# A change to a kernel

A Trainium2 kernel in raw Bass. Each change is traced through the code before it is run; then its result is given, and at the end why.

## The inputs

From the reference program:

~~~python
D_MODEL = 1024
BATCH = 1
SEQ = 1024
DEPTH = 1
N_HEADS = 8
HEAD_DIM = 64
ATT_WIDTH = N_HEADS * HEAD_DIM
PATTERNS = ((128, 1), (512, 4), (2048, 16))
SSM_GROUPS = 16
SSM_GROUP_CH = 16
SSM_WIDTH = SSM_GROUPS * SSM_GROUP_CH
SSM_STATE = 64
D_FF = 2048
CONV_W = 3
IN_WIDTH = 3 * ATT_WIDTH + SSM_WIDTH + 2 * D_MODEL
EPS = 1e-6
NEG_INF = -1e30
CHUNK = 128
A_GROUPS = 8
A_WIDTH = 512
A_HEAD = A_WIDTH // A_GROUPS
B_WIDTH = 512
CONV_WIDTH = 3
C_WIDTH = 512
POOL_WINDOWS = (2, 4, 8, 16)
C_GROUP = C_WIDTH // len(POOL_WINDOWS)
IN_TOTAL = 3 * A_WIDTH + 4 * B_WIDTH + 2 * C_WIDTH + 3 * D_MODEL
RMS_EPS = 1e-6
LN_EPS = 1e-5
_first_inputs = second_inputs
_narrow_inputs = second_inputs
_drawn_inputs = setup_inputs
def setup_inputs(seed=0):
    out = dict(first_inputs(seed))
    for name, value in second_inputs(seed + 1).items():
        if name != "x":
            out[name + "_2"] = value
    return out
def setup_inputs(seed=0):
    import zlib
    import numpy as np
    out = dict(_drawn_inputs(seed))
    spreads = {}
    factors = {'g_mix': 8.0,
     'b_gate': 8.0,
     'a_re': 64.0,
     'a_im': 46.8,
     'log_dt': 55.544,
     'b_re': 64.0,
     'b_im': 57.88,
     'c_re': 64.0,
     'c_im': 58.752,
     'b_glu': 8.0,
     'g_ffn': 5.034,
     'b_conv': 7.328}
    for name, (base, spread) in spreads.items():
        noise = np.random.default_rng([zlib.crc32(name.encode()), seed]).standard_normal(out[name].shape)
        drawn = base * np.exp(spread * noise) if base else spread * noise
        out[name] = __import__('jax').numpy.asarray(drawn.astype(out[name].dtype))
    for name, factor in factors.items():
        out[name] = (out[name] * factor).astype(out[name].dtype)
    return out
~~~

## The kernel

This version passes the check below. Parts that the changes do not touch are left out, as marked.

~~~python
from contextlib import ExitStack, contextmanager
import numpy as np
import concourse.bass as bass
from concourse import mybir
ACT = mybir.ActivationFunctionType
ALU = mybir.AluOpType
F32 = mybir.dt.float32
F32R = mybir.dt.float32r
P = 128
T = 1024
D = 1024
KD = D // P
HALF = 512
NB = 256
HEADS, HD = 8, 64
ATT = HEADS * HD
KA = ATT // P
SSM = 256
# ... lines 19 to 26 stand in the diff
K2 = W2 // P
QB = T // P
WINDOWS = (2, 4, 8, 16)
RMS_EPS, LN_EPS = 1e-6, 1e-5
TWO_PI_PARTS = (6.28125, 4058 / 2**21, 2 * np.pi - 6.28125 - 4058 / 2**21)
ROUND = 1.5 * 2**23
MASKED = -1e30
N_US, N_GATE, N_QKV, N_PROJ, N_OUT, N_FFN = 0, 1, 9, 15, 19, 23
# ... lines 35 to 40 stand in the diff
              conv_b_2=4)
ROWS_B = dict(w_conv=48, g_final=8, norm_g_2=8, conv_w_2=12, pool_scale_2=4)
def places(rows):
    at, out = 0, {}
    for name, n in rows.items():
        out[name] = at
# ... lines 47 to 54 stand in the diff
    def __call__(self, ins):
        ins.then_inc(self.sem, 1)
# ... lines 57 to 59 left out
    def loop(self, trips, per):
        start = self.base + self.n
        with self.eng.Fori(0, trips) as i:
            self.base, self.n = i * per + start, 0
            yield i
            assert self.n == per, (self.n, per)
        self.base, self.n = start + trips * per, 0
def constants():
    p, x = np.arange(P)[:, None], np.arange(T)[None, :]
    delta = p + (T - P) - x
    count = ((delta >= 0) & (delta <= 128)).astype(np.float64)
# ... lines 71 to 87 stand in the diff
    ctx = ExitStack()
    with ctx:
        base = -(-nc.sbuf_base // 32) * 32
        kib = 1024
        def at(name, shape, offset, dt=F32):
            return nc.alloc_sbuf_tensor_at(name, shape, dt, offset=base + offset)
# ... lines 94 to 101 left out
        CONST = 144 * kib
        spot = [CONST]
        def keep(name, shape, dt=F32):
            n = int(np.prod(shape[1:])) * 4
            t = at(name, shape, spot[0], dt)
            spot[0] += -(-n // 32) * 32
            return t
        ident = keep("ident", [P, P])
        ones = keep("ones", [P, P])
        cols_a = keep("cols_a", [P, P])
        cols_b = keep("cols_b", [P, P])
        mod = keep("mod", [P, 48])
        eps_rms = keep("eps_rms", [P, 1])
# ... lines 115 to 131 stand in the diff
        ln_g = keep("ln_g", [P, W2])
        ln_b = keep("ln_b", [P, W2])
        bs_row = keep("bs_row", [P, K2, P])
        w_pool = keep("w_pool", [P, 4, P])
        inv = keep("inv", [P, 4, 16])
        bn = keep("bn", [P, QB, 6])
        bn_mv = keep("bn_mv", [P, QB, 2])
        ln_rstd = keep("ln_rstd", [P, QB])
# ... lines 140 to 146 stand in the diff
        h_t = at("h_t", [P, KD, T], 160 * kib)
        ada_w = at("ada_w", [P, N_ADA_EARLY, KD, NB], 0)
# ... lines 149 to 155 left out
        nrm = at("nrm", [P, 2, T], 104 * kib)
# ... lines 157 to 169 stand in the diff
        k_ll = at("k_ll", [P, 2, T], 16 * kib, F32R)
# ... lines 171 to 173 left out
        bias = at("bias", [P, 2, T], 52 * kib)
# ... lines 175 to 181 left out
        ys_h = at("ys_h", [P, 2, T], 168 * kib, F32R)
        ys_l = at("ys_l", [P, 2, T], 176 * kib, F32R)
# ... lines 184 to 201 left out
        tiles = [(hh, qb) for hh in range(2) for long in range(QB - 1, QB // 2 - 1, -1) for qb in (long, QB - 1 - long)]
        NT = len(tiles)
        STAGED = 7
        ps = ctx.enter_context(nc.psum_tensor("ps", [P, 4, T], F32))
# ... lines 206 to 215 stand in the diff
            ah_ready a_ready xb_read bc_read bz_read bg_read bp_ready bh_ready b_ready xc_read pooled
            pool_done cz_read cp_ready ch_ready sa_ready pa_read sb_ready pb_read mb_ready sc_ready pc_read
            mc_ready m2_high m2_ready s5_in dt_ready lrdt_ready angle_ready turn_ready mod2_ready passed
# ... lines 219 to 223 left out
        gate_out, gate_back = pair("gate_out"), pair("gate_back")
        h_back, x2_back, row_out = pair("h_back"), pair("x2_back"), pair("row_out")
        ada0_in, x2_out = pair("ada0_in", N_ADA_EARLY // 2), pair("x2_out")
        at_a, n_a = places(ROWS_A)
        at_b, n_b = places(ROWS_B)
        assert n_a == P
        def col_a(name, j=0, n=1):
            return cols_a[:, at_a[name] + j:at_a[name] + j + n]
# ... lines 232 to 236 left out
        def slot(i):
            return ps[:, i, :]
# ... lines 239 to 261 left out
                sp.sem_inc(s["passed"], 1)
# ... lines 263 to 280 left out
                    sp.sem_inc(s["passed"], 1)
# ... lines 282 to 323 left out
                        sp.sem_inc(s["passed"], 1)
# ... lines 325 to 385 left out
            def split(n, k, landed, before=None, kc=KD, landed_ssm=None, place=None):
                src = raw[:, k] if place is None else place
                pool.wait_ge(w_in_[k], landed)
                if landed_ssm:
                    pool.wait_ge(ws_in[k], landed_ssm)
                if before is not None:
                    pool.wait_ge(s["gemm"], before)
                pool.sem_inc(s["passed"], 1)
                for half, done in enumerate((s["w_half"], s["w_split"])):
                    c = slice(half * kc // 2, (half + 1) * kc // 2)
                    nc.gpsimd.tensor_scalar(w_h[:, k, c, :], src[:, c, :], 1.0, None, ALU.mult).then_inc(s["w_high"], 1)
                    pool.wait_ge(s["w_high"], 2 * n + half + 1)
                    nc.gpsimd.tensor_tensor(w_l[:, k, c, :], src[:, c, :],
                                            w_h[:, k, c, :].bitcast(F32), ALU.subtract).then_inc(done, 1)
# ... lines 400 to 411 left out
            stage_step = Steps(pool, s["staged"])
# ... lines 413 to 451 left out
        def _(pe):
# ... lines 453 to 465 left out
            def product_pair(slots, k, kc, high, low, ready, base=0):
                for c in range(kc):
                    pe.wait_ge(ready, base + (c + 1))
                    for cg in range(2):
                        for th in range(2):
                            tok = slice(HALF * th, HALF * th + HALF)
                            for p, (w, x) in enumerate(((w_h, high), (w_h, low), (w_l, high))):
                                last = nc.tensor.matmul(slot(slots[cg])[:, tok], w[:, k, c, P * cg:P * cg + P], x[:, c, tok],
                                                        start=(c == 0 and p == 0), stop=(c == kc - 1 and p == 2),
                                                        skip_group_check=True)
                        if c == kc - 1:
                            last.then_inc(s["gemm"], 1)
            def rows_chunk(dst, k, t0, t, c):
                tok = slice((t0 + t) * P, (t0 + t + 1) * P)
                for p, (w, x) in enumerate(((w_h, act_h), (w_h, act_l), (w_l, act_h))):
                    last = nc.tensor.matmul(dst[:, NB * t:NB * t + NB], x[:, c, tok], w[:, k, c, :],
                                            start=(c == 0 and p == 0), stop=(c == KD - 1 and p == 2),
                                            skip_group_check=True)
                return last
            def product_rows(dst, k, t0):
                for t in range(4):
                    for c in range(KD):
                        last = rows_chunk(dst, k, t0, t, c)
# ... lines 489 to 536 stand in the diff
            nc.tensor.transpose(slot(0)[:, P:P + n_b], rows[0:n_b, 1, :], ident[0:n_b, 0:n_b]).then_inc(s["colt"], 1)
# ... lines 538 to 571 left out
            def ada_columns(i):
# ... lines 573 to 576 left out
                for b in (2 * i, 2 * i + 1):
                    dst = slot(2)[:, 2 * b:2 * b + 2]
# ... lines 579 to 591 left out
            for i in range(SUMMED, N_ADA_EARLY // 2):
# ... lines 593 to 613 stand in the diff
                    split_done(2 * i + N_QKV + b)
                    for cg in range(2):
                        if b:
                            pe.wait_ge(s["qkv_read"], AHEAD + 4 * i + cg + 1)
                        else:
                            pe.wait_ge(s["qkv_read"], AHEAD + 4 * i)
                        product(slot(cg), 1 - b, cg, KD, act_h, act_l).then_inc(s["gemm"], 1)
            for b in range(2):
                split_done(N_QKV + 4 + b)
                for h in range(2):
                    pe.wait_ge(s["qkv_read"], AHEAD + 8 + 2 * b + h - 1)
                    product_rows(slot(h), 1 - b, 4 * h).then_inc(s["gemm"], 1)
            pe.wait_ge(s["yg_ready"], 2)
            for o in range(2):
                for th in range(2):
                    tok = slice(HALF * th, HALF * th + HALF)
# ... lines 630 to 832 left out
            for p in range(2):
# ... lines 834 to 841 left out
                for cg in range(2):
                    c = 2 * p + cg
                    pe.wait_ge(s["pooled"], c + 1)
                    for th in range(2):
                        tok = slice(HALF * th, HALF * th + HALF)
# ... lines 847 to 858 left out
            pe.wait_ge(s["y_ready"], AHEAD + KD)
            for t in range(QB):
                if t >= 4:
                    pe.wait_ge(s["orow"], t - 3)
                for c in range(KD):
                    last = nc.tensor.transpose(slot(t % 4)[:, P * c:P * c + P], y_t[:, c, P * t:P * t + P], ident[:])
                last.then_inc(s["otr2"], 1)
        @block.scalar
# ... lines 867 to 878 stand in the diff
                                  a["log_dt"][0].rearrange("(t g) -> g t", g=2)[g].partition_broadcast(NSTATE))\
                       .then_inc(s["s5_in"], 16)
            act.dma_start(w_glu[:], a["w_glu"][0].rearrange("(k p) n -> p k n", p=P)).then_inc(s["s5_in"], 16)
            act.wait_ge(s["colt_read"], 1)
            A.activation(c_act[:], col_a("c", 0, KD), ACT.Silu).then_inc(s["c_ready"], 1)
# ... lines 884 to 890 stand in the diff
            def squares(k, ready, ahead=0):
                for c in range(KD):
                    if k == 0:
                        act.wait_ge(s["tr"], c + 1)
                        A.activation(h_t[:, c, :], slot(c % 4), ACT.Copy).then_inc(s["h_ready"], 1)
# ... lines 896 to 921 left out
            act.wait_ge(s["h_out"], 16)
# ... lines 923 to 961 stand in the diff
                    act.wait_ge(s["gemm"], 2 * i + units_before(N_QKV) + b + 1)
                    A.activation(qk[:, bass.ds(2 * i + b, 1), :].rearrange("p a n -> p (a n)"), slot(b), ACT.Copy)\
                     .then_inc(s["qkv_read"], 1)
            for b in range(2):
                for h in range(2):
                    act.wait_ge(s["gemm"], units_before(N_QKV + 4 + b) + h + 1)
                    A.activation(v_tok[:, 4 * h:4 * h + 4, NB * b:NB * b + NB],
                                 slot(h).rearrange("p (t n) -> p t n", t=4), ACT.Copy).then_inc(s["qkv_read"], 1)
            act.wait_ge(s["qkv_read"], AHEAD + 12)
# ... lines 971 to 1010 left out
            act.wait_ge(s["staged"], 4 * STAGED - 4)
            act.dma_start(proj_raw[:, 0:KA, :], weights("w_proj_att", slice(0, NB), k=KA)).then_inc(w_in_[1], 16)
            act.dma_start(proj_raw[:, KA:KA + 2, :], weights("w_proj_ssm", slice(0, NB), k=2)).then_inc(ws_in[1], 16)
            heads(HEADS // 2 - 1, True)
# ... lines 1015 to 1021 stand in the diff
                A.activation(in2_h[:, c, :], slot(c), ACT.Copy).then_inc(s["oh_ready"], 1)
            with act.Fori(0, 2) as i:
# ... lines 1024 to 1031 left out
            with act.Fori(0, 4) as q:
                for p in range(2):
                    for cg in range(2):
# ... lines 1035 to 1040 left out
                        A.activation(conv[:, cg, :], slot(cg), ACT.Identity,
                                     scale=cols_b[:, bass.ds(4 * q + (at_b["w_conv"] + c), 1)],
# ... lines 1043 to 1151 left out
        def _(dve):
# ... lines 1153 to 1158 left out
            ldt, dt, lrdt, ang, abr, abi, nr, den_, rcp, fr, fi, t0, t1 = (par[:, i, :] for i in range(13))
# ... lines 1160 to 1170 left out
                step(v.scalar_tensor_tensor(rest, turns, -part, rest, ALU.mult, ALU.add))
            step(v.tensor_scalar(rest, rest, 3.1415925, -3.1415925, ALU.min, ALU.max))
# ... lines 1173 to 1181 stand in the diff
            step(v.tensor_tensor(den_, den_, t0, ALU.add))
            step(v.reciprocal(rcp, den_))
            for dst, x, y, op in ((fr, nr, abi, ALU.add), (fi, abi, nr, ALU.subtract)):
# ... lines 1185 to 1224 left out
            def norm(nu, g, shift, rstd):
# ... lines 1226 to 1230 left out
                for c in range(KD):
                    dve.wait_ge(s["hi_ready"], KD * nu + c + 1)
                    high = act_h[:, c, :].bitcast(F32)
                    if shift is None:
                        ins = v.tensor_tensor(act_l[:, c, :], nrm[:, c % 2, :], high, ALU.subtract)
                    else:
                        ins = v.scalar_tensor_tensor(act_l[:, c, :], nrm[:, c % 2, :], shift(c), high, ALU.add, ALU.subtract)
# ... lines 1238 to 1249 left out
            dve.wait_ge(s["mod_ready"], 1)
# ... lines 1251 to 1328 stand in the diff
                                            log8[:, keys], ALU.mult, ALU.add))
            def smallest(p, t):
                e, qb = tiles[t % NT]
                n = (qb + 1) * P
                dve.wait_ge(s["s_ready"], NT * p + t + 1)
                if t >= 3:
                    if t % 2:
                        dve.wait_ge(s["pt0"], AHEAD + NT * p + t - 3)
                    else:
                        dve.wait_ge(s["pt1"], QB * p + (t - 4) // 2 + 1)
                dve.sem_inc(s["passed"], 1)
# ... lines 1340 to 1387 left out
            for o in range(2):
                dve.wait_ge(s["sig_ready"], 2)
                v.tensor_tensor(yg[:, o, :], yg[:, o, :], gate_st[:, o, :], ALU.mult).then_inc(s["y_gated"], 1)
# ... lines 1391 to 1397 left out
            v.scalar_tensor_tensor(gain[:, 1], mod[:, 4 * KD:5 * KD], 1.0, col_a("g_ffn", 0, KD), ALU.add, ALU.mult)\
# ... lines 1399 to 1405 stand in the diff
            dve.wait_ge(s["ys_ready"], 2)
            with step.loop(2, 4) as i:
                for b in range(2):
                    for cg in range(2):
                        c = 2 * b + cg
                        dve.wait_ge(gate_back[cg], 64 * i + 32 * (b + 1))
                        dve.wait_ge(s["gemm"], 8 * i + units_before(N_PROJ) + 4 * b + 2 * cg + 2)
                        step(v.tensor_tensor(mix[:, 0, :], slot(2 * cg), gate_in[:, cg, 0, :], ALU.mult))
                        v.tensor_tensor(mix[:, 1, :], slot(2 * cg + 1), gate_in[:, cg, 1, :], ALU.mult)\
                         .then_inc(s["proj_read"], 1)
# ... lines 1416 to 1616 left out
                v.tensor_tensor(br[:, cg, :], br[:, cg, :], slot(2 + cg), ALU.mult).then_inc(s["pc_read"], 1)
                dve.wait_ge(s["pc_read"], AHEAD + c + 1)
                v.tensor_tensor(merged[:, c, :], merged[:, c, :], br[:, cg, :], ALU.add).then_inc(s["mc_ready"], 1)
# ... lines 1620 to 1624 left out
                v.tensor_tensor(y_t[:, c, :], y_t[:, c, :], slot(c % 4), ALU.add).then_inc(s["y_ready"], 1)
# ... lines 1626 to 1645 left out
~~~

## The check

Each version is built for the chip and then run in the instruction-level simulator with its race detector on. The run must end, and the outputs must be finite and agree with the reference within bounds. A version can fail by a data race, a semaphore race, a deadlock, NaN or inf, wrong values, a read of memory that it has not written, or a refusal by the build. The simulator fills memory that was never written with NaN and refuses most reads of bytes that still belong to an earlier tile. The race detector takes semaphore waits and drains, with what follows from them, as order. Queue order serves between TensorE's matmuls and transposes, except in the row-tile case below; on another engine it does not order a compute instruction's write after an earlier compute instruction's read, whatever the distance. It also counts as data races, when nothing orders them, two engines on one PSUM bank and 32-partition quadrant, reads included; two matmuls from different row tiles of one tiling mode into one bank and quadrant; and two Pool instructions in which different Q7 cores both read or both write the same 16 partitions, the cores being counted from each operand's start partition. A wait on an engine's compute instruction covers its earlier compute instructions. Most reads of SBUF or PSUM bytes last written under another tensor's name are refused, padding included.

## Change 1, to the kernel above

~~~diff
--- before.py
+++ after.py
@@ -19,8 +19,9 @@
 GROUPS, GCH, NSTATE = 16, 16, 64
 STILES = GROUPS * NSTATE // P
 LOGT = 10
-LOGS = 6
-SHORT = 2**LOGS
+CHUNK = 8
+NCH = T // CHUNK
+LOGC = 3
 FF = 2048
 CONV = 3
 W2 = 512
@@ -35,6 +36,9 @@
 N_V2, N_A, N_GA, N_B, N_GB, N_C, N_GC, N_WO, N_END = 55, 57, 61, 69, 77, 85, 89, 97, 101
 N_ADA_EARLY, N_ADA = 8, 24
 SUMMED = 2
+S5_PE = dict(cct_done=1, drive_done=2, taps_done=4, bu_ready=5, local_done=7, y_done=8)
+S5_DVE = dict(zeros_ready=1, krylov_ready=2, ct_ready=4, read_out_ready=5, bu_read=6, x_ready=8, y_read=9)
+S5_ACT = dict(drive_ready=1, taps_ready=3, yc_ready=4)
 def units_before(n):
     return 2 * n if n <= N_PROJ else 30 + 4 * (n - N_PROJ) if n <= N_OUT else 2 * n + 8
 ROWS_A = dict(b_ada=48, g_mix=8, b_gate=16, g_ffn=8, b_conv=16, c=8, a_re=8, a_im=8, d_skip=2, b_glu=2,
@@ -47,8 +51,8 @@
         at += n
     return out, at
 AHEAD = 1
-RAISED = """gate_read bu_read qkv_read o_ready proj_read out_read down_read y_ready pv f_ready pa_read
-    pb_read pc_read mb_ready mc_ready bct_done y_done sa_ready sb_ready sc_ready pt0 sm_ready""".split()
+RAISED = """gate_read qkv_read o_ready proj_read out_read down_read y_ready pv f_ready pa_read
+    pb_read pc_read mb_ready mc_ready sa_ready sb_ready sc_ready pt0 sm_ready""".split()
 class Steps:
     def __init__(self, eng, sem):
         self.eng, self.sem, self.base, self.n = eng, sem, 0, 0
@@ -71,17 +75,11 @@
     count += (delta >= 0) & (delta <= 512) & (delta % 4 == 0)
     count += (delta >= 0) & (delta <= 2048) & (delta % 16 == 0)
     log8 = np.where(count > 0, 8 * np.log(np.maximum(count, 1)), MASKED)
-    ch, st = np.arange(P)[None, None, :], np.arange(P)[:, None, None]
-    k = np.arange(4)[None, :, None]
-    mask_b = (ch // GCH == 2 * k + st // NSTATE)
-    mask_c = mask_b.transpose(2, 1, 0)
     inv = np.stack([1.0 / np.minimum(np.arange(1, 17), w) for w in WINDOWS])
     return dict(
         k_ident=np.eye(P, dtype=np.float32),
         k_delta=np.ascontiguousarray(delta, np.float32),
         k_log8=np.ascontiguousarray(log8, np.float32),
-        k_mask_b=np.ascontiguousarray(mask_b, np.float32),
-        k_mask_c=np.ascontiguousarray(mask_c, np.float32),
         k_inv=np.ascontiguousarray(np.broadcast_to(inv[None], (P, 4, 16)), np.float32),
     )
 def build(nc, a, out):
@@ -115,17 +113,15 @@
         gain = keep("gain", [P, 2, KD])
         c_act = keep("c_act", [P, KD])
         late = spot[0]
-        mask_b = keep("mask_b", [P, 4, P])
-        mask_c = keep("mask_c", [P, 4, P])
         bb = keep("bb", [P, 2, STILES, GCH])
-        cc = keep("cc", [P, 2, 2, NSTATE])
-        mag = keep("mag", [P, STILES])
+        cc = keep("cc", [P, 2, 2, 2, NSTATE])
+        ct = keep("ct", [P, 3, STILES, GCH])
+        mag = keep("mag", [P, STILES, LOGC + 1])
         turn = keep("turn", [P, 2, STILES, LOGT])
-        cur = keep("cur", [P, 2, 4, LOGT])
-        cmag = keep("cmag", [P, 4])
-        bct_place = spot[0]
-        bct = keep("bct", [P, 2, 4, P])
+        step_turn = keep("step_turn", [P, 2, STILES, LOGC + 1])
+        power = keep("power", [P, 2, STILES, CHUNK + 1])
         w_glu = keep("w_glu", [P, 2, SSM])
+        prep = keep("prep", [P, 4, STILES, LOGT])
         assert spot[0] <= 160 * kib, spot[0] / kib
         spot[0] = late
         wst = keep("wst", [P, 8, P])
@@ -140,7 +136,6 @@
         assert spot[0] <= 160 * kib, spot[0] / kib
         x_tok = at("x_tok", [P, QB, D], 96 * kib)
         rows = at("rows", [P, 2, P], 200 * kib)
-        prep = at("prep", [P, 4, STILES, LOGT], bct_place)
         b_in = at("b_in", [P, 2, STILES, GCH], 201 * kib)
         prep2 = at("prep2", [P, STILES, GCH], 202 * kib + 512)
         par = at("par", [P, 13, STILES], 202 * kib)
@@ -157,13 +152,20 @@
         rstd2 = at("rstd2", [P, 2, T], 112 * kib)
         qk = at("qk", [P, 2 * KA, T], 96 * kib)
         s5 = at("s5", [P, 8, T], 96 * kib)
-        turns0 = at("turns0", [P, 2, STILES, SHORT], 203 * kib)
-        part0 = at("part0", [P, 2, 2, STILES, SHORT // 2], 96 * kib)
+        part0 = at("part0", [P, 2, 2, STILES, NCH // 2], 104 * kib)
+        u_c = at("u_c", [P, GROUPS, NCH], 120 * kib)
+        krylov = at("krylov", [P, 2, STILES, CHUNK, GCH], 168 * kib)
+        drive = at("drive", [P, STILES, 2, P], 176 * kib)
+        read_out = at("read_out", [P, 2, STILES, CHUNK, GCH], 168 * kib)
+        y_c = at("y_c", [P, GROUPS, NCH], 176 * kib)
+        toep = at("toep", [P, GROUPS, P], 160 * kib)
+        taps_s = at("taps_s", [P, GROUPS, GCH], 200 * kib)
+        zeros = at("zeros", [P, 2, (CHUNK - 1) * GCH], 201 * kib)
+        decay = at("decay", [P, STILES, NCH], 203 * kib)
         yg = at("yg", [P, 2, T], 160 * kib)
         v_tok = at("v_tok", [P, QB, ATT], 168 * kib)
         us = at("us", [P, 2, T], 184 * kib)
         gate_st = at("gate_st", [P, 2, T], 192 * kib)
-        bc = at("bc", [P, 4, P], 200 * kib)
         o_tok = at("o_tok", [P, QB, ATT], 184 * kib)
         q2 = at("q2", [P, 2, T], 0, F32R)
         k_hh = at("k_hh", [P, 2, T], 8 * kib, F32R)
@@ -206,10 +208,12 @@
         gates_d = nc.dram_tensor("gates_scratch", [2 * KD, P, T], F32).ap()
         h_d = nc.dram_tensor("h_scratch", [KD, P, T], F32).ap()
         x2_d = nc.dram_tensor("x2_scratch", [KD, P, T], F32).ap()
+        us_d = nc.dram_tensor("us_scratch", [2, P, T], F32).ap()
+        ys_d = nc.dram_tensor("ys_scratch", [2, P, T], F32).ap()
+        taps_d = nc.dram_tensor("taps_scratch", [GROUPS, GCH, 2 * CHUNK - 1, GCH], F32).ap()
         names = """vec_in const_in x_in late_in attn_in g_row_in dve act colt colt_read c_ready consts_ready tr
             h_ready h_out ada_done mod_ready mod_read sq_ready sq_used std_ready rstd_ready t_ready hi_ready
-            u_ready w_high w_half w_split gemm us_ready gate_read bc_ready bct_done bct_copied bu_ready bu_read
-            x_ready y_done y_read yg_ready qkv_read glu_done sig_ready ys_ready staged s_ready sm_ready
+            u_ready w_high w_half w_split gemm us_ready gate_read s5_pe s5_dve s5_act s5_store u_in s5_load yg_ready qkv_read glu_done sig_ready ys_ready staged s_ready sm_ready
             p_ready pt0 pt1 ptc0 ptc1 pv o_ready otr oh_ready ot_ready ysh proj_read mix_ready mh_ready
             merged_ready out_read acc_ready silu_ready a_read v_read fh_ready f_ready down_read x2_ready
             sums_ready ada_summed gate_half ada_row row_copied ptshort k0_ready ms2_ready diag_ready rstd2_ready wst_done wst_ready wst_masked v2_read vn_ready au_read sg_done sg_read az_read ap_ready
@@ -489,48 +493,65 @@
                 return last
             def split_done(n):
                 pe.wait_ge(s["w_split"], n + 1)
-            def gate_unit(ch, t, cg):
+            def gate_unit(j):
+                t, cg = j // 2, j % 2
                 if cg == 0:
-                    split_done(4 * ch + N_GATE + t)
-                j = 2 * t + cg
+                    split_done(N_GATE + t)
                 for th in range(2):
-                    if j:
-                        pe.wait_ge(s["gate_read"], AHEAD + 16 * ch + 2 * j + th - 1)
-                    else:
-                        pe.wait_ge(s["gate_read"], AHEAD + 16 * ch)
+                    pe.wait_ge(s["gate_read"], AHEAD + (2 * j + th - 1 if j else 0))
                     product_half(slot(0), (N_GATE + t) % 2, cg, KD, act_h, act_l, th)\
                         .then_inc(s["gemm"] if th else s["gate_half"], 1)
-            def s5_matrices(ch, t):
-                pe.wait_ge(s["bc_ready"], 4 * ch + t + 1)
-                if t:
-                    pe.wait_ge(s["bu_read"], AHEAD + 8 * ch + 2 * t - 1)
-                else:
-                    pe.wait_ge(s["bu_read"], AHEAD + 8 * ch)
-                for m in range(4):
-                    last = nc.tensor.transpose(slot(1)[:, P * m:P * m + P], bc[:, m, :], ident[:])
-                last.then_inc(s["bct_done"], 1)
-            def s5_in(ch, t):
-                pe.wait_ge(s["bct_copied"], 4 * ch + t + 1)
-                if t:
-                    pe.wait_ge(s["bu_read"], AHEAD + 8 * ch + 2 * t)
+            def group_rows(g):
+                return slice(NSTATE * (g % 2), NSTATE * (g % 2) + NSTATE)
+            def s5_columns():
                 for m in range(2):
-                    for th in range(2):
-                        tok = HALF * th
-                        last = nc.tensor.matmul(slot(1 + m)[:, tok:tok + HALF], bct[:, t % 2, m, :],
-                                                us[:, bass.ds(ch, 1), tok:tok + HALF].rearrange("p a n -> p (a n)"),
-                                                start=True, stop=True)
-                    last.then_inc(s["bu_ready"], 1)
-            def s5_out(ch, t):
-                pe.wait_ge(s["x_ready"], 4 * ch + t + 1)
-                if t == 0:
-                    pe.wait_ge(s["y_read"], ch)
-                for th in range(2):
-                    tok = slice(HALF * th, HALF * th + HALF)
+                    for h in range(2):
+                        last = nc.tensor.transpose(slot(3)[:, P * (2 * m + h):P * (2 * m + h) + P],
+                                                   cc[:, m, h].rearrange("p a n -> p (a n)"), ident[:])
+                last.then_inc(s["s5_pe"], 1)
+            def s5_matrices():
+                pe.wait_ge(s["s5_dve"], S5_DVE["krylov_ready"] + 1)
+                for j in range(STILES):
                     for m in range(2):
-                        last = nc.tensor.matmul(slot(3)[:, tok], bct[:, t % 2, 2 + m, :], s5[:, 6 + m, tok],
-                                                start=(t == 0 and m == 0), stop=(t == 3 and m == 1),
-                                                skip_group_check=True)
-                last.then_inc(s["y_done"], 1)
+                        last = nc.tensor.transpose(slot(1 + j // 4)[:, P * (2 * (j % 4) + m):P * (2 * (j % 4) + m) + P],
+                                                   krylov[:, m, j].rearrange("p t c -> p (t c)"), ident[:])
+                    if j % 4 == 3:
+                        last.then_inc(s["s5_pe"], 1)
+                pe.wait_ge(s["s5_dve"], S5_DVE["ct_ready"])
+                for g in range(GROUPS):
+                    for m in range(2):
+                        last = nc.tensor.matmul(slot(3)[:, HALF * (g % 2) + GCH * (g // 2):HALF * (g % 2) + GCH * (g // 2 + 1)],
+                                                krylov[group_rows(g), m, g // 2].rearrange("p t c -> p (t c)"),
+                                                ct[group_rows(g), 2 * m, g // 2, :], start=(m == 0), stop=(m == 1))
+                last.then_inc(s["s5_pe"], 1)
+            def s5_in():
+                pe.wait_ge(s["s5_act"], S5_ACT["drive_ready"] + 1)
+                pe.wait_ge(s["u_in"], 16 * CHUNK)
+                for m in range(2):
+                    for g in range(GROUPS):
+                        j = g // 2
+                        last = nc.tensor.matmul(slot(1 + m)[group_rows(g), NCH * j:NCH * j + NCH],
+                                                drive[:, j, m, group_rows(g)], u_c[:, g, :], start=True, stop=True)
+                    last.then_inc(s["s5_pe"], 1)
+            def s5_local():
+                pe.wait_ge(s["s5_load"], 16 * CHUNK)
+                pe.wait_ge(s["s5_dve"], S5_DVE["bu_read"] + 1)
+                for g in range(GROUPS):
+                    last = nc.tensor.matmul(slot(1 + g % 2)[:, NCH * (g // 2):NCH * (g // 2) + NCH], toep[:, g, :], u_c[:, g, :],
+                                            start=(g // 2 % 4 == 0), stop=False, skip_group_check=True)
+                last.then_inc(s["s5_pe"], 1)
+            def s5_out():
+                pe.wait_ge(s["s5_dve"], S5_DVE["read_out_ready"])
+                pe.wait_ge(s["s5_dve"], S5_DVE["x_ready"])
+                for g in range(GROUPS):
+                    j = g // 2
+                    for m in range(2):
+                        last = nc.tensor.matmul(slot(1 + g % 2)[:, NCH * j:NCH * j + NCH],
+                                                read_out[group_rows(g), m, j].rearrange("p t c -> p (t c)"),
+                                                s5[group_rows(g), 6 + m, NCH * j:NCH * j + NCH],
+                                                start=False, stop=(m == 1), skip_group_check=True)
+                    if g >= GROUPS - 2:
+                        last.then_inc(s["s5_pe"], 1)
             pe.wait_ge(s["vec_in"], 16 * (len(ROWS_A) + len(ROWS_B)))
             pe.wait_ge(s["const_in"], 16)
             nc.tensor.transpose(slot(0)[:, 0:P], rows[:, 0, :], ident[:])
@@ -593,21 +614,15 @@
                 ada_columns(i)
             split_done(0)
             product_pair((0, 1), 0, KD, act_h, act_l, s["u_ready"])
+            pe.wait_ge(s["s5_in"], 16 * 9)
+            s5_columns()
             pe.wait_ge(s["us_ready"], 2)
             pe.wait_ge(s["mod_read"], 1)
-            with pe.Fori(0, 2) as ch:
-                s5_matrices(ch, 0)
-                s5_in(ch, 0)
-                for t in range(4):
-                    gate_unit(ch, t, 0)
-                    if t:
-                        s5_out(ch, t - 1)
-                    if t < 3:
-                        s5_matrices(ch, t + 1)
-                    gate_unit(ch, t, 1)
-                    if t < 3:
-                        s5_in(ch, t + 1)
-                s5_out(ch, 3)
+            between = {3: s5_matrices, 5: s5_in, 7: s5_local, 9: s5_out}
+            for j in range(2 * KD):
+                gate_unit(j)
+                if j in between:
+                    between[j]()
             pe.wait_ge(s["gate_read"], AHEAD + 4 * KD)
             with pe.Fori(0, 2) as i:
                 for b in range(2):
@@ -867,12 +882,12 @@
         def _(act):
             A = nc.scalar
             step = Steps(act, s["act"])
-            act.dma_start(mask_b[:], a["k_mask_b"]).then_inc(s["s5_in"], 16)
-            act.dma_start(mask_c[:], a["k_mask_c"]).then_inc(s["s5_in"], 16)
             for m, name in enumerate(("b_re", "b_im")):
                 act.dma_start(b_in[:, m], a[name][0].rearrange("(t g) n c -> (g n) t c", g=2)).then_inc(s["s5_in"], 16)
             for m, name in enumerate(("c_re", "c_im")):
-                act.dma_start(cc[:, m], a[name][0].rearrange("(h g) c n -> (g c) h n", h=2)).then_inc(s["s5_in"], 16)
+                for copy in range(2):
+                    act.dma_start(cc[:, m, :, copy, :], a[name][0].rearrange("(h g) c n -> (g c) h n", h=2))\
+                       .then_inc(s["s5_in"], 16)
             with nc.allow_non_contiguous_dma(reason="sixteen time steps, one value for each state"):
                 for g in range(2):
                     act.dma_start(par[NSTATE * g:NSTATE * g + NSTATE, 0, :],
@@ -884,7 +899,8 @@
             act.wait_ge(s["s5_in"], 16 * 9)
             A.activation(par[:, 1, :], par[:, 0, :], ACT.Exp).then_inc(s["dt_ready"], 1)
             act.wait_ge(s["lrdt_ready"], 1)
-            step(A.activation(mag[:], par[:, 2, :], ACT.Exp))
+            for i in range(LOGC + 1):
+                step(A.activation(mag[:, :, i], par[:, 2, :], ACT.Exp, scale=float(2**i)))
             act.wait_ge(s["angle_ready"], 1)
             step(A.activation(turn[:, 0], prep[:, 3, :, :], ACT.Sin))
             A.activation(turn[:, 1], prep[:, 2, :, :], ACT.Sin).then_inc(s["turn_ready"], 1)
@@ -923,39 +939,75 @@
             act.wait_ge(s["u_ready"], KD)
             for cg in range(2):
                 act.wait_ge(s["gemm"], cg + 1)
-                A.activation(us[:, cg, :], slot(cg), ACT.Copy).then_inc(s["us_ready"], 1)
-            def gate(ch, j):
+                A.activation(us[:, cg, :].rearrange("p (t k) -> p k t", t=CHUNK),
+                             slot(cg).rearrange("p (k t) -> p k t", t=CHUNK), ACT.Copy).then_inc(s["us_ready"], 1)
+            for cg in range(2):
+                act.wait_ge(s["us_ready"], cg + 1)
+                act.dma_start(us_d[cg], us[:, cg, :]).then_inc(s["s5_store"], 16)
+            def gate(j):
                 k = j % 2
                 if j >= 2:
-                    act.wait_ge(gate_out[k], AHEAD + 64 * ch + 16 * (j // 2))
-                else:
-                    act.wait_ge(gate_out[k], AHEAD + 64 * ch)
+                    act.wait_ge(gate_out[k], AHEAD + 16 * (j // 2))
                 for th in range(2):
                     tok = slice(HALF * th, HALF * th + HALF)
                     if th:
-                        act.wait_ge(s["gemm"], 8 * ch + units_before(N_GATE) + j + 1)
+                        act.wait_ge(s["gemm"], units_before(N_GATE) + j + 1)
                     else:
-                        act.wait_ge(s["gate_half"], 8 * ch + j + 1)
-                    act.sem_inc(s["passed"], 1)
+                        act.wait_ge(s["gate_half"], j + 1)
                     A.activation(gate_st[:, k, tok], slot(0)[:, tok], ACT.Sigmoid,
-                                 bias=cols_a[:, bass.ds(8 * ch + (at_a["b_gate"] + j), 1)]).then_inc(s["gate_read"], 1)
-                act.wait_ge(s["gate_read"], AHEAD + 16 * ch + 2 * j + 2)
-                act.dma_start(gates_d[bass.ds(8 * ch + j, 1)].rearrange("a p t -> p (a t)"), gate_st[:, k, :])\
-                   .then_inc(gate_out[k], 16)
-            def matrices(ch, t):
-                act.wait_ge(s["bct_done"], AHEAD + 4 * ch + t + 1)
-                A.activation(bct[:, t % 2].rearrange("p m n -> p (m n)"), slot(1)[:, 0:4 * P], ACT.Copy)\
-                 .then_inc(s["bct_copied"], 1)
-            with act.Fori(0, 2) as ch:
-                matrices(ch, 0)
-                for t in range(4):
-                    gate(ch, 2 * t)
-                    if t < 3:
-                        matrices(ch, t + 1)
-                    gate(ch, 2 * t + 1)
-                act.wait_ge(s["y_read"], ch + 1)
-                y = yg[:, bass.ds(ch, 1), :].rearrange("p a n -> p (a n)")
-                A.activation(y, y, ACT.Gelu_apprx_tanh).then_inc(s["yg_ready"], 1)
+                                 bias=col_a("b_gate", j)).then_inc(s["gate_read"], 1)
+                act.wait_ge(s["gate_read"], AHEAD + 2 * j + 2)
+                act.dma_start(gates_d[j], gate_st[:, k, :]).then_inc(gate_out[k], 16)
+            def chunks_back():
+                act.wait_ge(s["s5_store"], 32)
+                for i in range(CHUNK):
+                    act.dma_start(u_c[GCH * i:GCH * i + GCH, :, :],
+                                  us_d.rearrange("h (g c) (t k) -> t c (h g) k", c=GCH, t=CHUNK)[CHUNK - 1 - i])\
+                       .then_inc(s["u_in"], 16)
+            def matrices():
+                for i in range(2):
+                    act.wait_ge(s["s5_pe"], S5_PE["drive_done"] + i)
+                    A.activation(drive[:, 4 * i:4 * i + 4].rearrange("p j m n -> p (j m n)"), slot(1 + i), ACT.Copy)\
+                     .then_inc(s["s5_act"], 1)
+                act.wait_ge(s["s5_pe"], S5_PE["taps_done"])
+                A.activation(taps_s[:].rearrange("p (j g) c -> p g j c", g=2),
+                             slot(3).rearrange("p (g j c) -> p g j c", g=2, c=GCH)[:, :, 0:STILES, :], ACT.Copy)\
+                 .then_inc(s["s5_act"], 1)
+                act.wait_ge(s["s5_dve"], S5_DVE["zeros_ready"])
+                act.dma_start(taps_d[:, :, 0:CHUNK - 1, :].rearrange("(a g) c q e -> (g c) a (q e)", a=2), zeros[:])\
+                   .then_inc(s["s5_store"], 16)
+                act.wait_ge(s["s5_act"], S5_ACT["taps_ready"])
+                for i in range(CHUNK):
+                    act.dma_start(taps_d.rearrange("g c q e -> q c g e")[CHUNK - 1 + i],
+                                  taps_s[GCH * i:GCH * i + GCH, :, :]).then_inc(s["s5_store"], 16)
+            def toeplitz():
+                act.wait_ge(s["s5_store"], 16 * (3 + CHUNK))
+                for i in range(CHUNK):
+                    act.dma_start(toep[GCH * i:GCH * i + GCH, :, :],
+                                  taps_d.rearrange("g c q e -> c g (q e)")[:, :, GCH * i:GCH * i + P])\
+                       .then_inc(s["s5_load"], 16)
+            def chunks_out():
+                for i in range(2):
+                    act.wait_ge(s["s5_pe"], S5_PE["y_done"] + i)
+                    A.activation(y_c[:].rearrange("p (j g) k -> p g j k", g=2)[:, i],
+                                 slot(1 + i).rearrange("p (j k) -> p j k", j=STILES), ACT.Copy)\
+                     .then_inc(s["s5_act"], 1)
+                act.wait_ge(s["s5_act"], S5_ACT["yc_ready"] + 1)
+                for i in range(CHUNK):
+                    act.dma_start(ys_d.rearrange("h (g c) (t k) -> t c (h g) k", c=GCH, t=CHUNK)[i],
+                                  y_c[GCH * i:GCH * i + GCH, :, :]).then_inc(s["s5_store"], 16)
+            def outputs_back():
+                act.wait_ge(s["s5_store"], 16 * (3 + 2 * CHUNK))
+                for h in range(2):
+                    act.dma_start(yg[:, h, :], ys_d[h]).then_inc(s["s5_load"], 16)
+            behind = {1: chunks_back, 4: matrices, 5: toeplitz, 10: chunks_out, 12: outputs_back}
+            for j in range(2 * KD):
+                gate(j)
+                if j in behind:
+                    behind[j]()
+            for ch in range(2):
+                act.wait_ge(s["s5_dve"], S5_DVE["y_read"] + ch)
+                A.activation(yg[:, ch, :], yg[:, ch, :], ACT.Gelu_apprx_tanh).then_inc(s["yg_ready"], 1)
             act.wait_ge(s["yg_ready"], 2)
             with act.Fori(0, 4) as i:
                 for b in range(2):
@@ -1015,7 +1067,8 @@
             act.wait_ge(s["staged"], HEADS * STAGED - 4)
             for o in range(2):
                 act.wait_ge(s["y_gated"], o + 1)
-                A.activation(ys_h[:, o, :], yg[:, o, :], ACT.Copy).then_inc(s["ysh"], 1)
+                A.activation(ys_h[:, o, :].rearrange("p (k t) -> p k t", t=CHUNK),
+                             yg[:, o, :].rearrange("p (t k) -> p k t", t=CHUNK), ACT.Copy).then_inc(s["ysh"], 1)
             act.wait_ge(s["w_split"], N_PROJ + 1)
             for c in range(KA):
                 act.wait_ge(s["otr"], c + 1)
@@ -1173,9 +1226,9 @@
             step(v.scalar_tensor_tensor(comp, rest, -1.0, rest, ALU.mult, ALU.min))
             v.tensor_scalar(comp, comp, np.pi / 2, None, ALU.add).then_inc(s["angle_ready"], 1)
             dve.wait_ge(s["turn_ready"], 1)
-            cos1, sin1 = turn[:, 0, :, 0], turn[:, 1, :, 0]
-            step(v.tensor_tensor(abr, mag[:], cos1, ALU.mult))
-            step(v.tensor_tensor(abi, mag[:], sin1, ALU.mult))
+            for m, ab in enumerate((abr, abi)):
+                step(v.tensor_tensor(step_turn[:, m], turn[:, m, :, 0:LOGC + 1], mag[:], ALU.mult))
+                step(v.tensor_copy(ab, step_turn[:, m, :, 0]))
             step(v.tensor_scalar(nr, abr, 1.0, None, ALU.subtract))
             step(v.tensor_tensor(den_, a_re, a_re, ALU.mult))
             step(v.tensor_tensor(t0, a_im, a_im, ALU.mult))
@@ -1251,78 +1304,81 @@
             norm(0, gain[:, 0], lambda c: mod[:, c:c + 1], slot(3))
             dve.wait_ge(s["h_out"], 16)
             dve.wait_ge(s["u_ready"], KD)
-            step(v.memset(turns0[:, 0, :, 0:1], 1.0))
-            step(v.memset(turns0[:, 1, :, 0:1], 0.0))
-            for j in range(LOGS):
-                n = 2**j
+            v.memset(zeros[:], 0.0).then_inc(s["s5_dve"], 1)
+            def doubled(table, n, by):
                 for m in range(2):
-                    by = turn[:, m, :, j].unsqueeze(1).unsqueeze(3).to_broadcast([P, 2, STILES, n])
-                    step(v.tensor_tensor(part0[:, m, :, :, 0:n], turns0[:, :, :, 0:n], by, ALU.mult))
+                    f = by(m).unsqueeze(1).unsqueeze(3).to_broadcast([P, 2, STILES, n])
+                    step(v.tensor_tensor(part0[:, m, :, :, 0:n], table[:, :, :, 0:n], f, ALU.mult))
                 for m, op in enumerate((ALU.subtract, ALU.add)):
-                    step(v.tensor_tensor(turns0[:, m, :, n:2 * n], part0[:, 0, m, :, 0:n], part0[:, 1, 1 - m, :, 0:n], op))
+                    step(v.tensor_tensor(table[:, m, :, n:2 * n], part0[:, 0, m, :, 0:n], part0[:, 1, 1 - m, :, 0:n], op))
+            spin = s5[:, 0:2, :].rearrange("p m (j k) -> p m j k", j=STILES)
+            for table in (power, spin):
+                step(v.memset(table[:, 0, :, 0:1], 1.0))
+                step(v.memset(table[:, 1, :, 0:1], 0.0))
+            for i in range(LOGC):
+                doubled(power, 2**i, lambda m, i=i: step_turn[:, m, :, i])
+            step(v.tensor_copy(power[:, :, :, CHUNK], step_turn[:, :, :, LOGC]))
             cs, sn, wa, wb, wd, we, xre, xim = (s5[:, i, :] for i in range(8))
-            def matrices(ch, t):
-                if t:
-                    dve.wait_ge(s["bct_done"], AHEAD + 4 * ch + t)
+            def by_state(x):
+                return x.rearrange("p (j k) -> p j k", j=STILES)
+            def steps_of(m, k0):
+                return power[:, m, :, k0:k0 + CHUNK].unsqueeze(3).to_broadcast([P, STILES, CHUNK, GCH])
+            def over_steps(x):
+                return x.unsqueeze(2).to_broadcast([P, STILES, CHUNK, GCH])
+            tmp = wd.rearrange("p (j t c) -> p j t c", j=STILES, t=CHUNK)
+            for m, (x, y, op) in enumerate(((0, 1, ALU.subtract), (1, 0, ALU.add))):
+                step(v.tensor_tensor(krylov[:, m], steps_of(0, 0), over_steps(bb[:, x]), ALU.mult))
+                step(v.tensor_tensor(tmp, steps_of(1, 0), over_steps(bb[:, y]), ALU.mult))
+                v.tensor_tensor(krylov[:, m], krylov[:, m], tmp, op).then_inc(s["s5_dve"], 1)
+                dve.wait_ge(s["s5_dve"], S5_DVE["krylov_ready"] + m)
+            dve.wait_ge(s["s5_pe"], S5_PE["cct_done"])
+            for g in range(2):
+                own = slice(NSTATE * g, NSTATE * g + NSTATE)
+                step(v.tensor_copy(ct[own, 0:2].rearrange("p m j c -> p (m j) c"),
+                                   slot(3)[own, 0:4 * P].rearrange("p (j g c) -> p j g c", g=2, c=GCH)[:, :, g, :]))
+            v.tensor_scalar(ct[:, 2], ct[:, 1], -1.0, None, ALU.mult).then_inc(s["s5_dve"], 1)
+            for i in range(LOGC, LOGT):
+                doubled(spin, 2**(i - LOGC), lambda m, i=i: turn[:, m, :, i])
+            step(v.tensor_copy(decay[:], mag[:, :, LOGC:LOGC + 1].to_broadcast([P, STILES, NCH])))
+            step(v.memset(decay[:, :, 0:1], 0.0))
+            dve.wait_ge(s["s5_pe"], S5_PE["drive_done"] + 1)
+            dve.wait_ge(s["s5_pe"], S5_PE["taps_done"])
+            dve.wait_ge(s["s5_dve"], S5_DVE["ct_ready"])
+            step(v.tensor_tensor(read_out[:, 0], steps_of(0, 1), over_steps(ct[:, 0]), ALU.mult))
+            step(v.tensor_tensor(tmp, steps_of(1, 1), over_steps(ct[:, 1]), ALU.mult))
+            step(v.tensor_tensor(read_out[:, 0], read_out[:, 0], tmp, ALU.subtract))
+            step(v.tensor_tensor(read_out[:, 1], steps_of(1, 1), over_steps(ct[:, 0]), ALU.mult))
+            step(v.tensor_tensor(tmp, steps_of(0, 1), over_steps(ct[:, 1]), ALU.mult))
+            v.scalar_tensor_tensor(read_out[:, 1], read_out[:, 1], -1.0, tmp, ALU.mult, ALU.subtract)\
+             .then_inc(s["s5_dve"], 1)
+            dve.wait_ge(s["s5_pe"], S5_PE["bu_ready"])
+            step(v.tensor_tensor(wa, cs, slot(1), ALU.mult))
+            v.tensor_tensor(wb, sn, slot(1), ALU.mult).then_inc(s["s5_dve"], 1)
+            dve.wait_ge(s["s5_pe"], S5_PE["bu_ready"] + 1)
+            dve.wait_ge(s["s5_dve"], S5_DVE["read_out_ready"])
+            step(v.tensor_tensor(wd, sn, slot(2), ALU.mult))
+            v.tensor_tensor(we, cs, slot(2), ALU.mult).then_inc(s["s5_dve"], 1)
+            dve.wait_ge(s["s5_dve"], S5_DVE["bu_read"] + 1)
+            step(v.tensor_tensor(wa, wa, wd, ALU.add))
+            step(v.tensor_tensor(we, we, wb, ALU.subtract))
+            held = decay[:].rearrange("p j k -> p (j k)")
+            step(v.tensor_tensor_scan(wd, held, wa, 0.0, ALU.mult, ALU.add))
+            step(v.tensor_tensor_scan(wb, held, we, 0.0, ALU.mult, ALU.add))
+            dve.wait_ge(s["s5_pe"], S5_PE["local_done"])
+            for x in (xre, xim):
+                step(v.memset(by_state(x)[:, :, 0:1], 0.0))
+            for x, (p, q, op) in ((xre, (cs, sn, ALU.subtract)), (xim, (sn, cs, ALU.add))):
+                step(v.tensor_tensor(wa, p, wd, ALU.mult))
+                step(v.tensor_tensor(we, q, wb, ALU.mult))
+                ins = v.tensor_tensor(by_state(x)[:, :, 1:NCH], by_state(wa)[:, :, 0:NCH - 1], by_state(we)[:, :, 0:NCH - 1], op)
+                if x is xre:
+                    step(ins)
                 else:
-                    dve.wait_ge(s["bct_done"], AHEAD + 4 * ch)
-                for m in range(2):
-                    rep = bb[:, m, bass.ds(4 * ch + t, 1), :].to_broadcast([P, P // GCH, GCH])
-                    step(v.tensor_tensor(bc[:, m, :].rearrange("p (a c) -> p a c", c=GCH),
-                                         mask_b[:, t, :].rearrange("p (a c) -> p a c", c=GCH), rep, ALU.mult))
-                rep = cc[:, 0, bass.ds(ch, 1), :].to_broadcast([P, 2, NSTATE])
-                step(v.tensor_tensor(bc[:, 2, :].rearrange("p (a n) -> p a n", a=2),
-                                     mask_c[:, t, :].rearrange("p (a n) -> p a n", a=2), rep, ALU.mult))
-                rep = cc[:, 1, bass.ds(ch, 1), :].to_broadcast([P, 2, NSTATE])
-                v.scalar_tensor_tensor(bc[:, 3, :].rearrange("p (a n) -> p a n", a=2), rep, -1.0,
-                                       mask_c[:, t, :].rearrange("p (a n) -> p a n", a=2), ALU.mult, ALU.mult)\
-                 .then_inc(s["bc_ready"], 1)
-            with step.loop(2, 227 - 16 * LOGS) as ch:
-                for m in range(2):
-                    step(v.tensor_copy(cur[:, m], turn[:, m, bass.ds(4 * ch, 4), :]))
-                step(v.tensor_copy(cmag[:], mag[:, bass.ds(4 * ch, 4)]))
-                matrices(ch, 0)
-                for t in range(4):
-                    for m, table in enumerate((cs, sn)):
-                        step(v.tensor_copy(table[:, 0:SHORT],
-                                           turns0[:, m, bass.ds(4 * ch + t, 1), :].rearrange("p a n -> p (a n)")))
-                    for j in range(LOGS, LOGT):
-                        n = 2**j
-                        c1, s1 = cur[:, 0, t, j:j + 1], cur[:, 1, t, j:j + 1]
-                        step(v.tensor_scalar(wa[:, 0:n], sn[:, 0:n], s1, None, ALU.mult))
-                        step(v.tensor_scalar(wb[:, 0:n], cs[:, 0:n], s1, None, ALU.mult))
-                        step(v.scalar_tensor_tensor(cs[:, n:2 * n], cs[:, 0:n], c1, wa[:, 0:n], ALU.mult, ALU.subtract))
-                        step(v.scalar_tensor_tensor(sn[:, n:2 * n], sn[:, 0:n], c1, wb[:, 0:n], ALU.mult, ALU.add))
-                    if t < 3:
-                        matrices(ch, t + 1)
-                    dve.wait_ge(s["bu_ready"], 8 * ch + 2 * t + 1)
-                    step(v.tensor_tensor(wa, cs, slot(1), ALU.mult))
-                    v.tensor_tensor(wb, sn, slot(1), ALU.mult).then_inc(s["bu_read"], 1)
-                    dve.wait_ge(s["bu_ready"], 8 * ch + 2 * t + 2)
-                    step(v.tensor_tensor(wd, sn, slot(2), ALU.mult))
-                    v.tensor_tensor(we, cs, slot(2), ALU.mult).then_inc(s["bu_read"], 1)
-                    dve.wait_ge(s["bu_read"], AHEAD + 8 * ch + 2 * t + 2)
-                    step(v.tensor_tensor(wa, wa, wd, ALU.add))
-                    step(v.tensor_tensor(we, we, wb, ALU.subtract))
-                    decay = cmag[:, t:t + 1].to_broadcast([P, T])
-                    step(v.tensor_tensor_scan(wd, decay, wa, 0.0, ALU.mult, ALU.add))
-                    step(v.tensor_tensor_scan(wb, decay, we, 0.0, ALU.mult, ALU.add))
-                    step(v.tensor_tensor(wa, cs, wd, ALU.mult))
-                    step(v.tensor_tensor(we, sn, wb, ALU.mult))
-                    if t:
-                        dve.wait_ge(s["y_done"], AHEAD + 4 * ch + t)
-                    else:
-                        dve.wait_ge(s["y_done"], AHEAD + 4 * ch)
-                    step(v.tensor_tensor(xre, wa, we, ALU.subtract))
-                    step(v.tensor_tensor(wa, sn, wd, ALU.mult))
-                    step(v.tensor_tensor(we, cs, wb, ALU.mult))
-                    v.tensor_tensor(xim, wa, we, ALU.add).then_inc(s["x_ready"], 1)
-                    dve.wait_ge(s["x_ready"], 4 * ch + t + 1)
-                dve.wait_ge(s["y_done"], AHEAD + 4 * ch + 4)
-                one = us[:, bass.ds(ch, 1), :].rearrange("p a n -> p (a n)")
-                dst = yg[:, bass.ds(ch, 1), :].rearrange("p a n -> p (a n)")
-                v.scalar_tensor_tensor(dst, one, cols_a[:, bass.ds(ch + at_a["d_skip"], 1)], slot(3), ALU.mult, ALU.add)\
-                 .then_inc(s["y_read"], 1)
+                    ins.then_inc(s["s5_dve"], 1)
+            for ch in range(2):
+                dve.wait_ge(s["s5_load"], 16 * (CHUNK + 2))
+                v.scalar_tensor_tensor(yg[:, ch, :], us[:, ch, :], col_a("d_skip", ch), yg[:, ch, :], ALU.mult, ALU.add)\
+                 .then_inc(s["s5_dve"], 1)
             dve.wait_ge(s["qkv_read"], AHEAD + 12)
             def head_bias(p, e, keys=slice(0, T)):
                 step(v.scalar_tensor_tensor(bias[:, e % 2, keys], delta[:, keys], slopes[:, bass.ds(2 * p + e, 1)],
@@ -1399,7 +1455,10 @@
              .then_inc(s["mod_ready"], 1)
             for o in range(2):
                 dve.wait_ge(s["ysh"], o + 1)
-                v.tensor_tensor(ys_l[:, o, :], yg[:, o, :], ys_h[:, o, :].bitcast(F32), ALU.subtract).then_inc(s["ys_ready"], 1)
+                v.tensor_tensor(ys_l[:, o, :].rearrange("p (k t) -> p k t", t=CHUNK),
+                                yg[:, o, :].rearrange("p (t k) -> p k t", t=CHUNK),
+                                ys_h[:, o, :].bitcast(F32).rearrange("p (k t) -> p k t", t=CHUNK), ALU.subtract)\
+                 .then_inc(s["ys_ready"], 1)
             for c in range(KA):
                 dve.wait_ge(s["oh_ready"], c + 1)
                 v.tensor_tensor(in2_l[:, c, :], slot(c), in2_h[:, c, :].bitcast(F32), ALU.subtract).then_inc(s["ot_ready"], 1)
~~~

### Trace

1. The hunks in order.
- Constants: `CHUNK`, `NCH` = 128 and `LOGC` replace `LOGS`/`SHORT`.
- Tick tables `S5_PE`, `S5_DVE`, `S5_ACT`; `RAISED` loses `bu_read`, `bct_done`, `y_done`.
- Masks leave `constants()`.
- Kept area: masks, `cur`, `cmag`, `bct` go; `cc` grows; `ct`, `step_turn`, `power`, `prep` come.
- Places: `part0` 104, `u_c` 120, `toep` 160, `krylov`/`read_out` 168, `drive`/`y_c` 176, `taps_s` 200, `zeros` 201, `decay` 203 KiB.
- DRAM scratch `us_d`, `ys_d`, `taps_d`; semaphores `s5_*` and `u_in`.
- PE: straight gate units with five S5 pieces, PSUM slots 0 to 3.
- ACT: doubled `cc` loads, four `mag` powers, permuted `us`, DMA round trips.
- DVE: `step_turn`, then chunked tables, scan and output.
- `ys_h`/`ys_l` undo the token permutation.

2. Space. From `late`: bb 1024, cc 2048, ct 1536, mag 128, turn 640, step_turn 256, power 576, w_glu 2048, prep 1280, in all 9536 bytes. Before: 4096 + 1024 + 1024 + 32 + 640 + 320 + 32 + 4096 + 2048 = 13312. The area shrinks. `decay` is 8·128·4 = 4096 bytes, exactly what `turns0` took at 203 KiB. When the later `wst` tenants load is in left-out lines.

3. Counts. `s5_in`: b 2, c 4, log_dt 2, w_glu 1 = 9; the waits say `16 * 9`. PE ticks: columns 1; `j % 4 == 3` gives 2 and 3; taps 4; `s5_in` 5, 6; local 7; `g >= GROUPS - 2` gives 8, 9. DVE: zeros 1, krylov 2 and 3, ct 4, read_out 5, bu_read 6 and 7, x 8, y 9 and 10. ACT: drive 1, 2; taps 3; y_c 4, 5. All equal the tables.

4. Gates. For j=0 both halves wait AHEAD; for j=7, th=0 the wait is AHEAD+13, which is the first half of unit 6; for j=15, th=1 AHEAD+30, the second half of unit 14. `gate_half` j+1 and `gemm` 2+j+1 are the old counts with ch folded in. `gate_out[k]` waits AHEAD+16·(j//2), the stores already made from that buffer. Weights run `N_GATE + 0..7`, as before.

5. Deadlock? PE runs units 0–3, matrices, 4, 5, in, 6, 7, local, 8, 9, out, 10–15. ACT runs gates 0, 1, chunks_back, 2–4, matrices, 5, toeplitz, 6–10, chunks_out, 11, 12, outputs_back, 13–15.
- PE matrices need only DVE ticks 3 and 4, and the latter needs `cct_done`, issued earlier.
- ACT matrices follow gate 4, whose unit PE issues after its own matrices. PE `s5_in` follows unit 5 and needs drive, which ACT makes before gate 5.
- `s5_local` needs toep (ACT after gate 5) and bu_read (DVE after ticks 5, 6). `s5_out` needs DVE 8, which needs PE 7. ACT gate 10 follows PE out.
No cycle.

6. Semaphore race? `s5_store` is issued by ACT alone: 2, then 1+8, then 8; waits 32, 176, 304 each equal everything issued so far. The DMA page of the Trainium skill warns that a partial sum from two DMAs in flight proves nothing; here each wait is for the full sum. PE waits `s5_load` 128 for toep; the two yg loads raise it only after `y_done`, hence after PE's wait. DVE waits 160, the whole.

7. PSUM. `s5_columns` fills slot 3's first bank after `product_pair` has waited for `u_ready` KD, which follows DVE's reads of slot 3 in `norm`. Slots 1 and 2 are guarded by `us_ready` 2 and `mod_read` 1. `s5_matrices` overwrites slot 3 only after `ct_ready`.
Row tiles: the taps use K=64 at partitions 0 or 64. Do two row tiles meet in a bank? `HALF * (g % 2)` puts even g in one bank and odd g in the other. `s5_out` uses `slot(1 + g % 2)`, the same separation. `s5_in` has K=128 and column tiles 0/64, in different quadrants.

8. Accumulate bits. Taps: m=0 starts, m=1 follows at once in that bank, so the next start clears only finished groups' bits. `s5_local`: `start=(g // 2 % 4 == 0)` starts columns 0 and 512 of each slot, one start per bank; the others find clear bits and overwrite. The PSUM page of the Trainium skill allows exactly this for disjoint columns. `s5_out` then adds with start=False where local set bits on all 128 partitions.

9. Handing slots back: does QKV write slot 1 while ACT still copies y? `chunks_out` runs behind gate 10, and PE waits `gate_read` AHEAD+32, raised by gate 15's ACT instruction. That wait covers the earlier ACT copies. DVE's reads end by tick 7, awaited in `s5_local`.

10. SBUF aliases.
- `krylov`→`read_out`: DVE waits PE 3 and 4, the last krylov readers.
- `drive`→`y_c`: ACT waits 8, after `s5_in`.
- `u_c`→`s5[6:8]`: the memsets wait `local_done`; column 0 by memset and 1..127 by the final op fill each x.
- `toep`→`yg`: loads follow `y_done` and overwrite all of yg.
- `part0` covers wa and wb, whose first writes as s5 follow the last doubling.
- `tmp` is wd; the scans' wd is preceded by a wait on `read_out_ready`.
- `zeros` over `b_in`, `taps_s` over `rows`: earlier readers finished through steps and PE ticks.
- `v_tok` over `y_c`: ACT waited for the ys stores. `qk` over s5 follows yg_ready.
Non-step DVE writes (krylov, ct, read_out, bu_read) have their explicit wait before dependent use.

11. Token order. `us` stores t·128+k. For i=0, `u_c` rows 0–15 hold time 7; for i=7, time 0. `drive` row (τ,c) is A^τB, so the product is Σ A^τ B u(7−τ), the chunk's end contribution. `toep` for i reads q=i+s; tap q−7 = s−(7−i), zeros below. The last slice ends at 112+128 = 240 = 15·16, in bounds. `taps_d` q 0–6 are written by zeros, 7–14 by the taps, so nothing is unwritten.

12. Columns of cc. The transpose gives column P(2m+h)+16g+c, hence group 8h+g; the copy splits it as j, g with group 2j+g, rows 64g+n, matching `bb`. The two `copy` loads provide both row halves.

13. Tables. `power` doubles 1→2→4→8 by step_turn 0, 1, 2; entry 8 is step_turn 3 = A^8. `steps_of(.,1)` takes entries 1..8. `spin` doubles 1..64 with turns 3..9, reaching 128 entries per tile; part0 holds 64. `mag[..., 3]` = exp(8·lrdt) is the chunk decay, with decay zeroed at k=0 so that the one scan restarts on each tile. Rotation by the conjugate, scan, and rotation back agree in sign; the shift to 1..127 gives the state on entry. `read_out` is Re and −Im, agreeing with C_re and −C_im.

14. Legality. DVE views have three free dimensions, e.g. [P,8,8,16]; the broadcast in `doubled` keeps the earlier [P,2,8,n] form. `ct[own]` and `slot(3)[own]` both begin at 0 or 64. `read_out[group_rows(g)]` and s5 share start partitions, as do krylov and ct. The new DMA runs are contiguous in the last dimension. Merges such as `(h g)` have uniform strides: 8·16·1024 equals the h step.

15. End. `yg` stays permuted through gelu; the printed gating is elementwise in that order, and `ysh` and `ys_l` both restore (k t). The GLU product mixes channels only; its left-out lines bear on this.

16. Weighing. The riskiest access is QKV's reuse of slot 1 after `chunks_out`; `pe.wait_ge(s["gate_read"], AHEAD + 4 * KD)` closes it. Second is `s5_out` adding onto the local sums from two row tiles, closed by `slot(1 + g % 2)`. No fault stands in the printed lines; the remaining risk is in left-out users of moved places. The forecast is a pass.

Verdict before the run: it passes the check (chance of passing: 82 in 100).

### Result

The version passed the check. It also gave the right result on a Trainium2 chip.

## Why change 1 passed

A near version failed with a data race:

~~~text
PsumBankConflict: PSUM bank conflict (core 0): PE WRITE(ps) and the earlier PE WRITE(ps) both use PSUM bank 6, partitions 0-31, and nothing orders them: the earlier instruction is PE instruction #418 and engine PE is only synchronized with PE instructions through #352. PSUM collision: two Tensor Engine matmuls from different row tiles (stationary operands at SBUF partitions 0 and 64, tiling mode 64x128) write the same PSUM bank quadrant (partitions 0-127 and 0-127) without ordering. The PE array runs different row tiles of one tiling mode concurrently; on trn2 this is NRT error 1004 (PSUM_COLLISION) at 4 or more fp32 columns per matmul and silently wrong sums at 1-2 columns.
[cut]
~~~

From that version to this one (the hunks that bear on the fault; 2 others are left out):

~~~diff
--- before.py
+++ after.py
@@ -522,5 +521,5 @@
                 for g in range(GROUPS):
                     for m in range(2):
-                        last = nc.tensor.matmul(slot(3)[:, GCH * g:GCH * g + GCH],
+                        last = nc.tensor.matmul(slot(3)[:, HALF * (g % 2) + GCH * (g // 2):HALF * (g % 2) + GCH * (g // 2 + 1)],
                                                 krylov[group_rows(g), m, g // 2].rearrange("p t c -> p (t c)"),
                                                 ct[group_rows(g), 2 * m, g // 2, :], start=(m == 0), stop=(m == 1))
@@ -539,6 +538,6 @@
                 pe.wait_ge(s["s5_dve"], S5_DVE["bu_read"] + 1)
                 for g in range(GROUPS):
-                    last = nc.tensor.matmul(slot(1 + g // 8)[:, NCH * (g % 8):NCH * (g % 8) + NCH], toep[:, g, :], u_c[:, g, :],
-                                            start=(g % 4 == 0), stop=False, skip_group_check=True)
+                    last = nc.tensor.matmul(slot(1 + g % 2)[:, NCH * (g // 2):NCH * (g // 2) + NCH], toep[:, g, :], u_c[:, g, :],
+                                            start=(g // 2 % 4 == 0), stop=False, skip_group_check=True)
                 last.then_inc(s["s5_pe"], 1)
             def s5_out():
@@ -548,9 +547,9 @@
                     j = g // 2
                     for m in range(2):
-                        last = nc.tensor.matmul(slot(1 + g // 8)[:, NCH * (g % 8):NCH * (g % 8) + NCH],
+                        last = nc.tensor.matmul(slot(1 + g % 2)[:, NCH * j:NCH * j + NCH],
                                                 read_out[group_rows(g), m, j].rearrange("p t c -> p (t c)"),
                                                 s5[group_rows(g), 6 + m, NCH * j:NCH * j + NCH],
                                                 start=False, stop=(m == 1), skip_group_check=True)
-                    if g % 8 == 7:
+                    if g >= GROUPS - 2:
                         last.then_inc(s["s5_pe"], 1)
             pe.wait_ge(s["vec_in"], 16 * (len(ROWS_A) + len(ROWS_B)))
@@ -972,5 +971,6 @@
                      .then_inc(s["s5_act"], 1)
                 act.wait_ge(s["s5_pe"], S5_PE["taps_done"])
-                A.activation(taps_s[:].rearrange("p g c -> p (g c)"), slot(3)[:, 0:GROUPS * GCH], ACT.Copy)\
+                A.activation(taps_s[:].rearrange("p (j g) c -> p g j c", g=2),
+                             slot(3).rearrange("p (g j c) -> p g j c", g=2, c=GCH)[:, :, 0:STILES, :], ACT.Copy)\
                  .then_inc(s["s5_act"], 1)
                 act.wait_ge(s["s5_dve"], S5_DVE["zeros_ready"])
@@ -990,5 +990,6 @@
                 for i in range(2):
                     act.wait_ge(s["s5_pe"], S5_PE["y_done"] + i)
-                    A.activation(y_c[:, 8 * i:8 * i + 8, :].rearrange("p g k -> p (g k)"), slot(1 + i), ACT.Copy)\
+                    A.activation(y_c[:].rearrange("p (j g) k -> p g j k", g=2)[:, i],
+                                 slot(1 + i).rearrange("p (j k) -> p j k", j=STILES), ACT.Copy)\
                      .then_inc(s["s5_act"], 1)
                 act.wait_ge(s["s5_act"], S5_ACT["yc_ready"] + 1)
~~~

The easiest place to break was the taps product in `s5_matrices`. Its operands are `krylov[group_rows(g), ...]` and `ct[group_rows(g), ...]`: 64 partitions starting at 0 for even `g` and at 64 for odd `g`, so two row tiles. Each matmul writes all 128 PSUM partitions.

The rule, stated by the message and the PSUM page: matmuls from different row tiles of one tiling mode may not write one bank and quadrant unordered; queue order does not serve there.

The near version wrote `slot(3)[:, GCH * g:GCH * g + GCH]`. Its 16 groups fill columns 0 to 255, all inside slot 3's first bank, which is bank 6. The message names bank 6, SBUF partitions 0 and 64 and mode 64x128. The pair is an even and an odd group of this loop, likely neighbours.

Here `HALF * (g % 2) + GCH * (g // 2)` puts even groups in bank 6 and odd ones in bank 7.

`s5_out` has the same operand split. With the near version's `slot(1 + g // 8)`, four groups in a row shared a bank too (the message as printed does not report that pair); `slot(1 + g % 2)` keeps the row tiles in different slots. `s5_local` follows that placement so that the sums meet, with `start=(g // 2 % 4 == 0)` once per bank. The copies into `taps_s` and `y_c` restore group order.

The trace in hindsight. The forecast was right. Step 7 decided it: it asked whether two row tiles meet in a bank and closed that with `HALF * (g % 2)` and `slot(1 + g % 2)`, the lines that separate this version from the failing one. Step 8 also holds: one start per bank, at columns 0 and 512. Step 16 ranked the reuse of slot 1 first and the row tiles in `s5_out` second; the near run shows the row tiles as the live danger, with bank 6 of the taps product reported. Steps 7 (reads of slot 3 in `norm`), 9, 10 and 15 rested partly on left-out lines. The pass settles their doubts for the simulator's check, and the chip's right result supports the values.

To carry over. When matmuls of one tiling mode use stationary operands at SBUF partitions 0 and 64, check that the two row tiles write different PSUM banks or quadrants, or are ordered by more than the queue; disjoint columns of one bank and quadrant are not enough.
